# Per-layer parameter copies moved off the start of the layer on the Vector engine, and filler matmuls added on the Tensor engine around its waits

A Trainium2 kernel in raw Bass, reviewed for correctness before it was run.

## The reference

~~~python
import math
import jax, jax.numpy as jnp
from jax import lax
import numpy as np
D_MODEL = 1024
BATCH = 1
SEQ = 256
DEPTH = 2
CHUNK = 128
A_GROUPS = 4
A_GROUP_DIM = 128
A_WIDTH = A_GROUPS * A_GROUP_DIM
B_HEADS = 4
B_HEAD_DIM = 128
B_WIDTH = B_HEADS * B_HEAD_DIM
B_ROT = B_HEAD_DIM // 4
IDX_HEADS = 4
IDX_DIM = 64
IDX_ROT = IDX_DIM // 4
TOPK_MAX = 256
Q_BLOCK = 128
C_WIDTH = 512
CONV_WIDTH = 3
N_BRANCH = 3
D_IN = 2 * A_WIDTH + 3 * B_WIDTH + IDX_HEADS * IDX_DIM + IDX_DIM + IDX_HEADS + 3 * C_WIDTH + N_BRANCH * D_MODEL
N_GROUPS = 4
EXP_PER_GROUP = 8
N_EXPERTS = N_GROUPS * EXP_PER_GROUP
TOP_K_EXP = 2
D_FF_EXPERT = 512
MOE_BLOCK = 128
ROPE_THETA = 500000.0
EPS = 1e-6
NEG = -1e30
kernel_name = "hybrid_gmlp_dsa_shortconv_hiermoe"
def rms_norm(x, g):
    xf = x.astype(jnp.float32)
    y = xf * lax.rsqrt(jnp.mean(xf * xf, axis=-1, keepdims=True) + EPS)
    return (y * g.astype(jnp.float32)).astype(x.dtype)
def layer_norm_noaffine(x):
    xf = x.astype(jnp.float32)
    mu = jnp.mean(xf, axis=-1, keepdims=True)
    var = jnp.mean(jnp.square(xf - mu), axis=-1, keepdims=True)
    return ((xf - mu) * lax.rsqrt(var + EPS)).astype(x.dtype)
def partial_rope(x, positions, rot_dim):
    half = rot_dim // 2
    inv_freq = jnp.float32(ROPE_THETA) ** (-jnp.arange(half, dtype=jnp.float32) * 2.0 / rot_dim)
    ang = positions.astype(jnp.float32)[..., None] * inv_freq
    cos = jnp.cos(ang)[:, :, None, :].astype(x.dtype)
    sin = jnp.sin(ang)[:, :, None, :].astype(x.dtype)
    x1 = x[..., :half]
    x2 = x[..., half:rot_dim]
    rest = x[..., rot_dim:]
    return jnp.concatenate([x1 * cos - x2 * sin, x1 * sin + x2 * cos, rest], axis=-1)
def gmlp_spatial(u, v, ws, bs):
    bsz, s, _ = u.shape
    n = s // CHUNK
    u = jax.nn.gelu(u)
    v = layer_norm_noaffine(jax.nn.gelu(v))
    vc = v.reshape(bsz, n, CHUNK, A_GROUPS, A_GROUP_DIM)
    causal = jnp.tril(jnp.ones((CHUNK, CHUNK), dtype=bool))
    wsm = jnp.where(causal[None], ws, jnp.zeros_like(ws))
    vm = jnp.einsum('gts,bnsgc->bntgc', wsm, vc) + bs.T[None, None, :, :, None]
    return u * vm.reshape(bsz, s, A_WIDTH)
def dsa_attention(q, k, v, qi, ki, wi, positions):
    bsz, s, _ = q.shape
    nblk = s // Q_BLOCK
    n_sel = min(TOPK_MAX, s // 4)
    q = partial_rope(q.reshape(bsz, s, B_HEADS, B_HEAD_DIM), positions, B_ROT)
    k = partial_rope(k.reshape(bsz, s, B_HEADS, B_HEAD_DIM), positions, B_ROT)
    v = v.reshape(bsz, s, B_HEADS, B_HEAD_DIM)
    qi = partial_rope(qi.reshape(bsz, s, IDX_HEADS, IDX_DIM), positions, IDX_ROT)
    ki = partial_rope(ki.reshape(bsz, s, 1, IDX_DIM), positions, IDX_ROT)[:, :, 0]
    wi = wi * (IDX_HEADS ** -0.5)
    key_pos = jnp.arange(s, dtype=jnp.int32)
    def to_blocks(a):
        return a.reshape(bsz, nblk, Q_BLOCK, *a.shape[2:]).swapaxes(0, 1)
    def block(args):
        qb, qib, wib, blk = args
        t = blk * Q_BLOCK + jnp.arange(Q_BLOCK, dtype=jnp.int32)
        rel = jax.nn.relu(jnp.einsum('bthd,bsd->bths', qib, ki).astype(jnp.float32) * (IDX_DIM ** -0.5))
        score = jnp.einsum('bths,bth->bts', rel, wib.astype(jnp.float32))
        causal = key_pos[None, :] <= t[:, None]
        score = jnp.where(causal[None], score, NEG)
        _, sel = lax.top_k(score, n_sel)
        valid = sel <= t[None, :, None]
        kg = jax.vmap(lambda a, i: a[i])(k, sel)
        vg = jax.vmap(lambda a, i: a[i])(v, sel)
        logit = jnp.einsum('bthd,btkhd->bhtk', qb, kg).astype(jnp.float32) * (B_HEAD_DIM ** -0.5)
        logit = jnp.where(valid[:, None], logit, NEG)
        p = jax.nn.softmax(logit, axis=-1).astype(vg.dtype)
        return jnp.einsum('bhtk,btkhd->bthd', p, vg)
    out = lax.map(block, (to_blocks(q), to_blocks(qi), to_blocks(wi), jnp.arange(nblk, dtype=jnp.int32)))
    return out.swapaxes(0, 1).reshape(bsz, s, B_WIDTH)
def short_gated_conv(cb, cc, cx, conv_w):
    z = cc * cx
    s = z.shape[1]
    zp = jnp.pad(z, ((0, 0), (CONV_WIDTH - 1, 0), (0, 0)))
    y = conv_w[0] * zp[:, 0:s]
    for i in range(1, CONV_WIDTH):
        y = y + conv_w[i] * zp[:, i:i + s]
    return cb * y
def token_mixers(h, positions, w_in, ws, bs, conv_w, w_proj_a, w_proj_b, w_proj_c, w_out):
    bsz, s, _ = h.shape
    proj = h @ w_in
    sizes = [A_WIDTH, A_WIDTH, B_WIDTH, B_WIDTH, B_WIDTH, IDX_HEADS * IDX_DIM, IDX_DIM, IDX_HEADS,
             C_WIDTH, C_WIDTH, C_WIDTH, N_BRANCH * D_MODEL]
    cuts = [int(c) for c in np.cumsum(sizes)[:-1]]
    u, va, q, k, vb, qi, ki, wi, cb, cc, cx, gates = jnp.split(proj, cuts, axis=-1)
    ya = gmlp_spatial(u, va, ws, bs)
    yb = dsa_attention(q, k, vb, qi, ki, wi, positions)
    yc = short_gated_conv(cb, cc, cx, conv_w)
    g = jax.nn.sigmoid(gates.astype(jnp.float32)).astype(h.dtype).reshape(bsz, s, N_BRANCH, D_MODEL)
    merged = g[:, :, 0] * (ya @ w_proj_a) + g[:, :, 1] * (yb @ w_proj_b) + g[:, :, 2] * (yc @ w_proj_c)
    return merged @ w_out
def hier_moe(h, rg_w, rg_b, re_w, re_b, w_gate, w_up, w_down):
    bsz, s, d = h.shape
    t_tok = bsz * s
    xt = h.reshape(t_tok, d)
    glog = (xt @ rg_w + rg_b).astype(jnp.float32)
    gprob = jax.nn.softmax(glog, axis=-1)
    grp = jnp.argmax(glog, axis=-1).astype(jnp.int32)
    gw = jnp.take_along_axis(gprob, grp[:, None], axis=1)[:, 0]
    elog = (xt @ re_w + re_b).astype(jnp.float32).reshape(t_tok, N_GROUPS, EXP_PER_GROUP)
    el = jnp.take_along_axis(elog, grp[:, None, None], axis=1)[:, 0]
    tv, ti = lax.top_k(el, TOP_K_EXP)
    tw = jax.nn.softmax(tv, axis=-1) * gw[:, None]
    n_assign = t_tok * TOP_K_EXP
    eid = (grp[:, None] * EXP_PER_GROUP + ti).reshape(n_assign)
    wts = tw.reshape(n_assign)
    tok = jnp.repeat(jnp.arange(t_tok, dtype=jnp.int32), TOP_K_EXP)
    order = jnp.argsort(eid)
    eid_s, wts_s, tok_s = eid[order], wts[order], tok[order]
    counts = jnp.bincount(eid, length=N_EXPERTS)
    start = jnp.cumsum(counts) - counts
    padded = ((counts + MOE_BLOCK - 1) // MOE_BLOCK) * MOE_BLOCK
    pend = jnp.cumsum(padded)
    pstart = pend - padded
    dest = pstart[eid_s] + (jnp.arange(n_assign, dtype=jnp.int32) - start[eid_s])
    n_blocks = -(-n_assign // MOE_BLOCK) + N_EXPERTS
    n_rows = n_blocks * MOE_BLOCK
    buf_tok = jnp.zeros((n_rows,), jnp.int32).at[dest].set(tok_s)
    buf_w = jnp.zeros((n_rows,), jnp.float32).at[dest].set(wts_s)
    block_exp = jnp.minimum(jnp.searchsorted(pend, jnp.arange(n_blocks, dtype=jnp.int32) * MOE_BLOCK, side='right'),
                            N_EXPERTS - 1).astype(jnp.int32)
    def expert_block(args):
        tok_b, e = args
        xb = xt[tok_b]
        hid = jax.nn.silu(xb @ w_gate[e]) * (xb @ w_up[e])
        return hid @ w_down[e]
    yb = lax.map(expert_block, (buf_tok.reshape(n_blocks, MOE_BLOCK), block_exp))
    yb = yb.reshape(n_rows, d) * buf_w[:, None].astype(xt.dtype)
    out = jnp.zeros((t_tok, d), xt.dtype).at[buf_tok].add(yb)
    return out.reshape(bsz, s, d)
def setup_inputs(seed: int = 0) -> dict:
    key = jax.random.key(seed)
    ks = jax.random.split(key, 20)
    f32 = jnp.float32
    nrm = lambda k, shape, scale: jax.random.normal(k, shape, f32) * scale
    return {
        "x": nrm(ks[0], (BATCH, SEQ, D_MODEL), 1.0),
        "positions": jnp.broadcast_to(jnp.arange(SEQ, dtype=jnp.int32), (BATCH, SEQ)),
        "norm_mix_g": 1.0 + nrm(ks[1], (DEPTH, D_MODEL), 0.02),
        "norm_ffn_g": 1.0 + nrm(ks[2], (DEPTH, D_MODEL), 0.02),
        "norm_final_g": 1.0 + nrm(ks[3], (D_MODEL,), 0.02),
        "w_in": nrm(ks[4], (DEPTH, D_MODEL, D_IN), D_MODEL ** -0.5),
        "gmlp_ws": nrm(ks[5], (DEPTH, A_GROUPS, CHUNK, CHUNK), CHUNK ** -0.5),
        "gmlp_b": 1.0 + nrm(ks[6], (DEPTH, A_GROUPS, CHUNK), 0.02),
        "conv_w": nrm(ks[7], (DEPTH, CONV_WIDTH, C_WIDTH), CONV_WIDTH ** -0.5),
        "w_proj_a": nrm(ks[8], (DEPTH, A_WIDTH, D_MODEL), A_WIDTH ** -0.5),
        "w_proj_b": nrm(ks[9], (DEPTH, B_WIDTH, D_MODEL), B_WIDTH ** -0.5),
        "w_proj_c": nrm(ks[10], (DEPTH, C_WIDTH, D_MODEL), C_WIDTH ** -0.5),
        "w_out": nrm(ks[11], (DEPTH, D_MODEL, D_MODEL), D_MODEL ** -0.5),
        "router_group_w": nrm(ks[12], (DEPTH, D_MODEL, N_GROUPS), D_MODEL ** -0.5),
        "router_group_b": nrm(ks[13], (DEPTH, N_GROUPS), 0.01),
        "router_expert_w": nrm(ks[14], (DEPTH, D_MODEL, N_EXPERTS), D_MODEL ** -0.5),
        "router_expert_b": nrm(ks[15], (DEPTH, N_EXPERTS), 0.01),
        "expert_w_gate": nrm(ks[16], (DEPTH, N_EXPERTS, D_MODEL, D_FF_EXPERT), D_MODEL ** -0.5),
        "expert_w_up": nrm(ks[17], (DEPTH, N_EXPERTS, D_MODEL, D_FF_EXPERT), D_MODEL ** -0.5),
        "expert_w_down": nrm(ks[18], (DEPTH, N_EXPERTS, D_FF_EXPERT, D_MODEL), D_FF_EXPERT ** -0.5),
    }
def reference(x, positions, norm_mix_g, norm_ffn_g, norm_final_g, w_in, gmlp_ws, gmlp_b, conv_w,
              w_proj_a, w_proj_b, w_proj_c, w_out, router_group_w, router_group_b,
              router_expert_w, router_expert_b, expert_w_gate, expert_w_up, expert_w_down):
    for l in range(DEPTH):
        h = rms_norm(x, norm_mix_g[l])
        x = x + token_mixers(h, positions, w_in[l], gmlp_ws[l], gmlp_b[l], conv_w[l],
                             w_proj_a[l], w_proj_b[l], w_proj_c[l], w_out[l])
        h = rms_norm(x, norm_ffn_g[l])
        x = x + hier_moe(h, router_group_w[l], router_group_b[l], router_expert_w[l], router_expert_b[l],
                         expert_w_gate[l], expert_w_up[l], expert_w_down[l])
    return rms_norm(x, norm_final_g)
_drawn_inputs = setup_inputs
def setup_inputs(seed=0):
    import zlib
    import numpy as np
    out = dict(_drawn_inputs(seed))
    spreads = {}
    factors = {'norm_final_g': 3.0, 'gmlp_b': 3.575, 'router_group_b': 6.879, 'router_expert_b': 5.078}
    for name, (base, spread) in spreads.items():
        noise = np.random.default_rng([zlib.crc32(name.encode()), seed]).standard_normal(out[name].shape)
        drawn = base * np.exp(spread * noise) if base else spread * noise
        out[name] = __import__('jax').numpy.asarray(drawn.astype(out[name].dtype))
    for name, factor in factors.items():
        out[name] = (out[name] * factor).astype(out[name].dtype)
    return out
~~~

## The kernel before

This version passed the check below.

Parts that the change does not touch are left out, as marked.

~~~python
from contextlib import ExitStack
import numpy as np
import concourse.bass as bass
from concourse import mybir
P = 128
ALU = mybir.AluOpType
ACT = mybir.ActivationFunctionType
AX = mybir.AxisListType
F32 = mybir.dt.float32
F32R = mybir.dt.float32r
I32 = mybir.dt.int32
U32 = mybir.dt.uint32
ROPE_THETA = 500000.0
EPS = 1e-6
NEG = -1e30
TAKEN = -3e38
TWO_PI = 2.0 * np.pi
TWO_PI_HI = 6.28125
TWO_PI_MID = float(np.float32((TWO_PI - TWO_PI_HI) * 2**20 // 1 / 2**20))
TWO_PI_LO = TWO_PI - TWO_PI_HI - TWO_PI_MID
ROUND_MAGIC = 1.5 * 2.0**23
def build_trunk(nc, x_in, positions, norm_mix_g, norm_ffn_g, norm_final_g, w_in, gmlp_ws, gmlp_b, conv_w,
                w_proj_a, w_proj_b, w_proj_c, w_out, router_group_w, router_group_b,
                router_expert_w, router_expert_b, expert_w_gate, expert_w_up, expert_w_down, out):
    _, S, D = x_in.shape
    DEPTH, _, D_IN = w_in.shape
    NT = S // P
    KC = D // P
    HEADS, HD = 4, P
    WB = HEADS * HD
    IH, IDIM = 4, 64
    ROT = HD // 4 // 2
    IROT = IDIM // 4 // 2
    TOPK = min(256, S // 4)
    CONV = conv_w.shape[1]
    NG = router_group_w.shape[2]
    NE = router_expert_w.shape[2]
    EPG = NE // NG
    FF = expert_w_gate.shape[3]
    FC = FF // P
    BLK = 64
    QB = P // BLK
    MAIN_QUADS = NE // QB
    OVER_BLOCKS = (2 * S) // BLK
    TAB_BLOCKS = OVER_BLOCKS + QB
    MAX_QUADS = MAIN_QUADS + OVER_BLOCKS // QB
    assert (S, D, NT, KC, FC) == (256, 1024, 2, 8, 4) and TOPK % 8 == 0 and TOPK <= P
    LOGIT_SCALE = float(HD) ** -0.5
    IDX_SCALE = float(IDIM) ** -0.5
    IDX_W_SCALE = float(IH) ** -0.5
    N_ROUTE = NG + NE
    C_U, C_VA = 0, WB
    C_Q, C_K, C_V = 2 * WB, 3 * WB, 4 * WB
    C_QI = 5 * WB
    N_IDX = IH * IDIM + IDIM + IH
    C_CB = C_QI + N_IDX
    C_CC, C_CX = C_CB + WB, C_CB + 2 * WB
    C_GATE = C_CB + 3 * WB
    assert C_GATE + 3 * D == D_IN
    SLOTS = 12
    SLOT = 2048
    GROUPS = [C_QI, C_Q, C_K, C_V, C_VA, C_U, C_CX, C_CC, C_CB] + [C_GATE + WB * i for i in range(6)]
    G_QI, G_Q, G_K, G_V, G_VA, G_U, G_CX, G_CC, G_CB, G_GATE0 = range(10)
    N_IN = len(GROUPS)
    N_PROJ = 6
    MIX_SLOTS = 2 * N_IN + N_PROJ + 4
    MIX_RING = 7
    HIGHS = 4
    LOW_X = MIX_RING + HIGHS
    assert LOW_X == SLOTS - 1
    MIX_SPAN = -(-MIX_SLOTS // MIX_RING) * MIX_RING
    PAD = MIX_SPAN - MIX_SLOTS
    QUAD_SLOTS = 6 * QB
    STAGES = 6
    assert QUAD_SLOTS == SLOTS
    N_RESULTS = N_IN + N_PROJ + 2
    MIX_USES = [sum(1 for p in range(PAD, MIX_SPAN) if p % MIX_RING == s) if s < MIX_RING else 0 for s in range(SLOTS)]
    P_OUT = {(part, half): MIX_SPAN - 4 + 2 * part + half for part in range(2) for half in range(2)}
# ... lines 79 to 92 left out
    DVE_MIX = 118
    with ExitStack() as ctx:
        place = {}
        def sb(name, shape, dt=F32):
            place[name] = -(-nc.sbuf_base // 32) * 32, shape
            return ctx.enter_context(nc.sbuf_tensor(name, shape, dt))
# ... lines 99 to 101 left out
        def psum(name):
            return ctx.enter_context(nc.psum_tensor(name, [P, 2, 512], F32))
        def sem(name):
            return ctx.enter_context(nc.semaphore(name))
# ... lines 106 to 207 left out
        NBL = NE + TAB_BLOCKS
# ... lines 209 to 279 left out
        wsT_act = sem("wsT_act")
        route_exp = sem("route_exp")
        trig_act = sem("trig_act")
        selT_act = sem("selT_act")
        silu_act = sem("silu_act")
        hidT_act = sem("hidT_act")
        y_act = sem("y_act")
        setup_link = sem("setup_link")
        dve_link = sem("dve_link")
        quad_link = sem("quad_link")
        setup_done = sem("setup_done")
        layer_cols = sem("layer_cols")
        inv_dve = sem("inv_dve")
        rstd_dve = sem("rstd_dve")
        xn_dve = sem("xn_dve")
        hT_dve = sem("hT_dve")
        low_dve = sem("low_dve")
        branch_low_dve = sem("branch_low_dve")
        merged_low_dve = sem("merged_low_dve")
        dve_out = sem("dve_out")
        idx_roped = sem("idx_roped")
        q_roped = sem("q_roped")
        k_roped = sem("k_roped")
        score_dve = sem("score_dve")
        exp_args = sem("exp_args")
# ... lines 305 to 307 left out
        ycT_done = sem("ycT_done")
        merged_done = sem("merged_done")
        route_args = sem("route_args")
        members = sem("members")
        quads_known = sem("quads_known")
        over_known = sem("over_known")
        sel_done = sem("sel_done")
        xT_done = sem("xT_done")
        hid_done = sem("hid_done")
        y_dve = sem("y_dve")
        x_added = sem("x_added")
        final_done = sem("final_done")
        on_act = [n for n in range(N_RESULTS) if n <= G_U or G_GATE0 <= n < N_IN]
        on_dve = [n for n in range(N_RESULTS) if n not in on_act]
        N_SETUP = 10
        block = ctx.enter_context(nc.Block())
        def alone(eng):
            eng.sem_inc(passed)
        def slot(s, n):
            return ring[:, s % SLOTS, 0:n]
        def unit_slots(unit):
            return [PAD + 2 * unit, PAD + 2 * unit + 1]
        def high_and_low(p):
            return [ring_parts[:, s, 0:words_of(p)] for s in (MIX_RING + p % HIGHS, p % MIX_RING)]
        def mix_slot(p):
            return ring[:, p % MIX_RING, 0:words_of(p)]
        def sync_program(sp):
# ... lines 335 to 337 left out
            with sp.Fori(0, DEPTH) as l:
                if_known = l * 1 + 1
                sp.wait_ge(quads_known, if_known)
                alone(sp)
                done = sp.value_load(quads_i[0:1, bass.ds(l, 1)], min_val=0, max_val=DEPTH * MAX_QUADS)
                def load(src, s, words):
                    dst = ring[:, s, 0:words]
# ... lines 345 to 347 left out
                for p in range(PAD, MIX_SPAN):
                    if p - MIX_RING >= PAD:
                        sp.wait_ge(mixed, l * N_RESULTS + result_of(p - MIX_RING))
                    else:
                        sp.wait_ge(quad_freed, done * STAGES + 1 + (p % MIX_RING) // QB)
                    alone(sp)
                    i = p - PAD
                    if i < 2 * N_IN:
# ... lines 356 to 371 left out
                    if i == 2 * G_CX:
                        sp.dma_start(ws_raw[:, :, :], gmlp_ws.rearrange("l g t s -> l t g s")[
                            bass.ds(l, 1)].rearrange("l t g s -> t (l g) s")).then_inc(ws_landed, 16)
                        sp.dma_start(bs_row[0:1, :], gmlp_b.rearrange("l g t -> l (g t)")[
                            bass.ds(l, 1)]).then_inc(ws_landed, 16)
                def load_quad(g, experts):
                    for p in range(QUAD_SLOTS):
# ... lines 379 to 393 left out
                with sp.Fori(0, MAIN_QUADS) as i:
                    load_quad(done + i, [l * NE + i * QB + j for j in range(QB)])
                sp.wait_ge(quads_known, l + 2)
                sp.wait_ge(over_known, l + 1)
                alone(sp)
# ... lines 399 to 410 left out
        def small_loads(sp):
            with nc.allow_non_contiguous_dma(reason="256 positions and a few gains"):
                sp.dma_start(rows[0:DEPTH * KC, :], norm_mix_g.rearrange("l (c p) -> (l c) p", p=P)).then_inc(small_landed, 16)
                sp.dma_start(rows[DEPTH * KC:, :], conv_w.rearrange("l k (c p) -> (l k c) p", p=P)).then_inc(small_landed, 16)
                sp.dma_start(pos_i[:, :], positions.rearrange("a (t p) -> p (a t)", p=P)).then_inc(small_landed, 16)
                sp.dma_start(g_ffn_all[:, :, :], norm_ffn_g.rearrange("l (p c) -> p l c", c=KC)).then_inc(small_landed, 16)
                sp.dma_start(rg_all[:, :, :, :].rearrange("p l c n -> p l (c n)"),
                             router_group_w.rearrange("l (p c) n -> p l (c n)", c=KC)).then_inc(small_landed, 16)
                sp.dma_start(re_all[:, :, :, :].rearrange("p l c n -> p l (c n)"),
                             router_expert_w.rearrange("l (p c) n -> p l (c n)", c=KC)).then_inc(small_landed, 16)
                sp.dma_start(rgb_all[:, :, :].rearrange("p l n -> p (l n)"),
                             router_group_b.rearrange("(a l) n -> a (l n)", a=1).to_broadcast([P, DEPTH * NG])).then_inc(small_landed, 16)
                sp.dma_start(reb_all[:, :, :].rearrange("p l n -> p (l n)"),
                             router_expert_b.rearrange("(a l) n -> a (l n)", a=1).to_broadcast([P, DEPTH * NE])).then_inc(small_landed, 16)
        N_SMALL = 8
        def pool_program(pool):
            gp = nc.gpsimd
            gp.memset(ident[:, :], 0.0).then_inc(zeroed, 1)
            gp.memset(before[:, :], 0.0).then_inc(zeroed, 1)
            gp.memset(causal[:, :], 0.0).then_inc(zeroed, 1)
            gp.memset(ones[:, :], 1.0)
            gp.memset(z[:, :, :], 0.0)
# ... lines 433 to 449 left out
            with pool.Fori(0, DEPTH) as l:
                pool.wait_ge(wsT_act, l + 1)
                alone(pool)
                gp.affine_select(out=wsT[:, :, :], in_=wsT[:, :, :], compare_op=ALU.is_ge, fill=0.0, base=0,
                                 pattern=[[0, HEADS], [1, P]], channel_multiplier=-1).then_inc(tri_done, 1)
        def scalar_program(act):
# ... lines 456 to 461 left out
            with act.Fori(0, DEPTH) as l:
                act.wait_ge(quads_known, l + 1)
                alone(act)
                start = act.value_load(quads_i[0:1, bass.ds(l, 1)], min_val=0, max_val=DEPTH * MAX_QUADS)
                def norm(which, gain, permuted):
                    sqrt_table()
                    if which == 0:
                        act.wait_ge(x_landed, 16 * NT)
                        act.wait_ge(x_added, start * 2 + 1)
                    else:
                        act.wait_ge(dve_out, (l + 1) * len(on_dve))
                    sc.activation(xn[:, 0:D], x[:, 0, :], ACT.Square, accum_out=ss[:, 0:1]).then_inc(ss_act, 1)
                    if which == 0:
                        high(unit_slots(0)[0])
                    root_of(2 * which)
                    act.wait_ge(rstd_dve, l * 2 + which + 1)
                    dst = xn[:, 0:D]
                    src = x[:, 0, :]
                    if permuted:
                        dst = dst.rearrange("p (c q) -> p c q", c=KC)
                        src = src.rearrange("p (q c) -> p c q", c=KC)
                    sc.activation(dst, src, ACT.Copy, scale=rstd[:, 0:1]).then_inc(xn_act, 1)
                    if which == 0:
                        high(unit_slots(0)[1])
                    act.wait_ge(layer_cols, l + 1)
                    dst = hT_high if which == 0 else hT
                    for b in range(4) if which == 0 else (0, 2):
                        act.wait_ge(hT_ps, l * 8 + which * 4 + b + 1)
                        for c in range(2):
                            ins = sc.activation(dst[:, 2 * b + c, :], (psA, psB)[b // 2][:, b % 2, c * S:(c + 1) * S], ACT.Copy,
                                                scale=gain[:, 2 * b + c:2 * b + c + 1])
                        ins.then_inc(hT_act, 1)
                def high(*ps):
                    for p in ps:
                        s = p % MIX_RING
                        k = sum(1 for q in range(PAD, p + 1) if q % MIX_RING == s)
                        act.wait_ge(landed[s], l * (16 * MIX_USES[s]) + start * 16 + 16 * k)
# ... lines 499 to 508 left out
                def result(n):
                    act.wait_ge(mixed, l * N_RESULTS + n + 1)
                    return (psA, psB)[n % 2]
                norm(0, g_mix, False)
                high(*unit_slots(1))
                ps = result(G_QI)
# ... lines 515 to 535 left out
                act.wait_ge(qT_ps, l + 1)
                sc.activation(qT.rearrange("p (b h) s -> p b (h s)", b=2), psD[:, :, :], ACT.Copy).then_inc(qT_act, 1)
                sc.activation(vg[:, :, :], result(G_VA)[:, :, :], ACT.Gelu_apprx_tanh).then_inc(act_out, 1)
                high(*unit_slots(6))
# ... lines 540 to 557 left out
                act.wait_ge(ybT_ps, l + 1)
                sc.activation(ybT[:, :, :].rearrange("p (b h) s -> p b (h s)", b=2), psD[:, :, :], ACT.Copy).then_inc(ybT_act, 1)
                act.wait_ge(wsT_ps, l + 1)
                sc.activation(wsT[:, :, :].rearrange("p h s -> p (h s)"), psC[:, 0, :], ACT.Copy).then_inc(wsT_act, 1)
# ... lines 562 to 577 left out
                sc.activation(ex[:, :, :], ex[:, :, :], ACT.Exp).then_inc(route_exp, 1)
                act.wait_ge(quads_known, l + 2)
                alone(act)
                end = act.value_load(quads_i[0:1, bass.ds(l + 1, 1)], min_val=MAIN_QUADS, max_val=DEPTH * MAX_QUADS)
                with act.Fori(start, end) as g:
                    act.wait_ge(selT_ps, g + 1)
                    sc.activation(selwT.rearrange("p t n -> p (t n)"), psD[:, 1, 0:S], ACT.Copy).then_inc(selT_act, 1)
                    act.wait_ge(quad_freed, g * STAGES + STAGES + 3)
                    sc.activation(silu, psB[:, 0, :], ACT.Silu).then_inc(silu_act, 1)
                    act.wait_ge(hidT_ps, g + 1)
                    sc.activation(hidT.rearrange("p c n -> p (c n)"), psD[:, 0, :], ACT.Copy).then_inc(hidT_act, 1)
                    act.wait_ge(quad_freed, g * STAGES + 2 * STAGES)
                    sc.activation(y[:, 0, :], psC[:, 0, :], ACT.Copy).then_inc(y_act, 1)
            act.wait_ge(quads_known, DEPTH + 1)
            last = act.value_load(quads_i[0:1, DEPTH:DEPTH + 1], min_val=MAIN_QUADS, max_val=DEPTH * MAX_QUADS)
            sqrt_table()
# ... lines 594 to 597 left out
        def vector_program(dve):
# ... lines 599 to 604 left out
            setup(v.memset(quads_f[:, :], 0.0))
            v.memset(quads_i[:, :], 0).then_inc(quads_known, 1)
            v.memset(total[:, :], 0.0).then_inc(x_added, 1)
            dve.wait_ge(small_landed, 16 * N_SMALL)
# ... lines 609 to 625 left out
            dve.wait_ge(cols_ps, 1)
            v.tensor_copy(cols[:, :], psD[:, 1, 0:cols.shape[1]]).then_inc(setup_done, 1)
            dve.wait_ge(setup_done, 1)
            def variance(src, scale, step):
# ... lines 630 to 637 left out
            with dve.Fori(0, DEPTH) as l:
                linked = [0]
                def link(ins, wait_alone=False):
                    linked[0] += 1
                    ins.then_inc(dve_link, 1)
                    dve.wait_ge(dve_link, l * DVE_MIX + linked[0])
                    if wait_alone:
                        alone(dve)
                def low(*ps):
                    for p in ps:
                        dve.wait_ge(high_act, l * MIX_SLOTS + p - PAD + 1)
                        high_part, low_part = high_and_low(p)
                        v.tensor_tensor(low_part, mix_slot(p), high_part, ALU.subtract).then_inc(low_dve, 1)
                def norm(which, gain, permuted):
                    link(v.tensor_tensor_reduce(xn[:, D:2 * D], x[:, 1, :], x[:, 1, :], 1.0, 0.0, ALU.mult, ALU.add, ss[:, 1:2]))
                    dve.wait_ge(ss_act, l * 2 + which + 1)
                    variance(ss[:, :], 1.0 / D, link)
                    newton_step(l * 3 + 2 * which + 1, link).then_inc(rstd_dve, 1)
                    dve.wait_ge(rstd_dve, l * 2 + which + 1)
                    dst, src = xn[:, D:2 * D], x[:, 1, :]
                    if permuted:
                        dst = dst.rearrange("p (c q) -> p c q", c=KC)
                        src = src.rearrange("p (q c) -> p c q", c=KC)
                    v.tensor_scalar(dst, src, rstd[:, 1:2], None, ALU.mult).then_inc(xn_dve, 1)
                    if which == 0:
                        low(*unit_slots(0))
                        for b in range(4):
                            dve.wait_ge(hT_act, l * 6 + b + 1)
                            for c in range(2):
                                m = 2 * b + c
                                ins = v.scalar_tensor_tensor(hT_low[:, m, :], (psA, psB)[b // 2][:, b % 2, c * S:(c + 1) * S],
                                                             gain[:, m:m + 1], hT_high[:, m, :], ALU.mult, ALU.subtract)
                            ins.then_inc(hT_dve, 1)
                        low(*unit_slots(1))
                        return
                    for b, ps in ((1, psA), (3, psB)):
                        dve.wait_ge(hT_ps, l * 8 + which * 4 + b + 1)
                        v.tensor_tensor(hT[:, 2 * b:2 * b + 2, :], ps[:, 1, :].rearrange("p (c s) -> p c s", c=2),
                                        gain[:, 2 * b:2 * b + 2].unsqueeze(2).to_broadcast([P, 2, S]), ALU.mult).then_inc(hT_dve, 1)
                def result(n):
                    dve.wait_ge(mixed, l * N_RESULTS + n + 1)
                    return (psA, psB)[n % 2]
                v.tensor_copy(w_conv[:, :], cols[:, bass.ds(l * (4 * CONV) + DEPTH * KC, 4 * CONV)])
                v.tensor_copy(g_ffn[:, :], g_ffn_all[:, bass.ds(l, 1), :].rearrange("p l c -> p (l c)"))
                v.tensor_copy(r_w[:, :, 0:NG], rg_all[:, bass.ds(l, 1), :, :].rearrange("p l c n -> p (l c) n"))
                v.tensor_copy(r_w[:, :, NG:], re_all[:, bass.ds(l, 1), :, :].rearrange("p l c n -> p (l c) n"))
                v.tensor_copy(r_b[:, 0:NG], rgb_all[:, bass.ds(l, 1), :].rearrange("p l n -> p (l n)"))
                v.tensor_copy(r_b[:, NG:], reb_all[:, bass.ds(l, 1), :].rearrange("p l n -> p (l n)"))
                v.tensor_copy(g_mix[:, :], cols[:, bass.ds(l * KC, KC)]).then_inc(layer_cols, 1)
                dve.wait_ge(layer_cols, l + 1)
                dve.wait_ge(quads_known, l + 1)
                alone(dve)
                start = dve.value_load(quads_i[0:1, bass.ds(l, 1)], min_val=0, max_val=DEPTH * MAX_QUADS)
                dve.wait_ge(x_landed, 16 * NT)
                norm(0, g_mix, False)
                def rope(view, cos_t, sin_t, heads, half):
                    n = NT * heads * half
                    t4 = [tmp[:, i * n:(i + 1) * n].rearrange("p (t h i) -> p t h i", t=NT, h=heads) for i in range(4)]
                    x1, x2 = view[:, :, :, 0:half], view[:, :, :, half:2 * half]
                    cb = cos_t.unsqueeze(2).to_broadcast([P, NT, heads, half])
                    sb_ = sin_t.unsqueeze(2).to_broadcast([P, NT, heads, half])
                    v.tensor_tensor(t4[0], x1, cb, ALU.mult)
                    v.tensor_tensor(t4[1], x2, sb_, ALU.mult)
                    v.tensor_tensor(t4[2], x1, sb_, ALU.mult)
                    link(v.tensor_tensor(t4[3], x2, cb, ALU.mult))
# ... lines 703 to 718 left out
                for b, terms, nk in ((0, p0, P), (1, rel, S)):
                    limit = causal[:, S - nk:S]
                    dve.wait_ge(rel_act, l * 2 + b + 1)
                    for h in range(IH):
# ... lines 723 to 773 left out
                yc = tmp[:, :].rearrange("p (m s) -> p m s", m=4)
                for k in range(CONV):
                    for m in range(4):
                        wk = w_conv[:, k * 4 + m:k * 4 + m + 1]
                        if k == 0:
                            ins = v.tensor_scalar(yc[:, m, :], z[:, m, 0:S], wk, None, ALU.mult)
                        else:
                            ins = v.scalar_tensor_tensor(yc[:, m, :], z[:, m, k:k + S], wk, yc[:, m, :], ALU.mult, ALU.add)
                    link(ins)
                ps = result(G_CB)
                v.tensor_tensor(ycT[:, :, :].rearrange("p (b m) s -> p b (m s)", b=2), ps[:, :, :],
                                tmp[:, :].rearrange("p (b n) -> p b n", b=2), ALU.mult).then_inc(dve_out, 1)
                low(*unit_slots(10))
                dve.wait_ge(ybT_act, l + 1)
                v.tensor_tensor(yb_low.rearrange("p (b h) s -> p b (h s)", b=2), psD[:, :, :],
                                ybT[:, :, :].rearrange("p (b h) s -> p b (h s)", b=2), ALU.subtract).then_inc(branch_low_dve, 1)
                dve.wait_ge(branch_act, l * 2 + 1)
                v.tensor_tensor(branch_low[2][:, :, :], ycT[:, :, :], branch_high[2][:, :, :], ALU.subtract).then_inc(branch_low_dve, 1)
                low(*unit_slots(11))
                dve.wait_ge(vm_ps, l + 1)
                dve.wait_ge(act_out, l * len(on_act) + 1 + on_act.index(G_U))
                uu = uT[:, :, :].rearrange("p (b h) s -> p b (h s)", b=2)
                v.tensor_tensor(uu, uu, psC[:, :, :], ALU.mult).then_inc(yaT_done, 1)
                low(*unit_slots(12))
                dve.wait_ge(branch_act, l * 2 + 2)
                v.tensor_tensor(branch_low[0][:, :, :], uT[:, :, :], ya_high, ALU.subtract).then_inc(branch_low_dve, 1)
                for unit in range(13, 17):
                    low(*unit_slots(unit))
                def merged_part(half):
                    dve.wait_ge(merged_act, l * 2 + half + 1)
                    part = slice(4 * half, 4 * half + 4)
                    v.tensor_tensor(merged_low[:, part, :], merged[:, part, :], merged_high[:, part, :],
                                    ALU.subtract).then_inc(merged_low_dve, 1)
                dve.wait_ge(act_out, (l + 1) * len(on_act))
                for half in range(2):
                    dst = merged[:, 4 * half:4 * half + 4, :].rearrange("p (b h) s -> p b (h s)", b=2)
                    t2 = tmp[:, :].rearrange("p (b n) -> p b n", b=2)
                    for branch in range(3):
                        n = N_IN + 3 * half + branch
                        gate = gates[:, 2 * branch + half].rearrange("p (b h) s -> p b (h s)", b=2)
                        v.tensor_tensor(dst if branch == 0 else t2, result(n)[:, :, :], gate, ALU.mult).then_inc(dve_out, 1)
                        dve.wait_ge(dve_out, l * len(on_dve) + 1 + on_dve.index(n))
                        if branch:
# ... lines 817 to 861 left out
                link(ins)
                v.tensor_tensor(ex[:, :, NG:NG + 1], etop[:, :, 1:2], etop[:, :, 0:1], ALU.subtract).then_inc(route_args, 1)
                link(v.tensor_copy(eidx[:, :, :], etop_i[:, :, 0:2]))
                for k, oh in ((0, oh0), (1, oh1)):
# ... lines 866 to 897 left out
                link(v.scalar_tensor_tensor(quads_f[:, :], total[:, :], float(MAIN_QUADS), quads_f[:, :], ALU.add, ALU.add))
                v.tensor_copy(quads_i[:, bass.ds(l + 1, 1)], quads_f[:, :]).then_inc(quads_known, 1)
                def gathered(g):
                    dve.wait_ge(gather_ps, g + l + 1)
# ... lines 902 to 920 left out
                def overflow_tables():
# ... lines 922 to 935 left out
                    for t in range(NT):
# ... lines 937 to 940 left out
                        link(v.tensor_reduce(wt_tab[:, t, NE:], over2, AX.X, ALU.add))
                dve.wait_ge(quads_known, l + 2)
                alone(dve)
                end = dve.value_load(quads_i[0:1, bass.ds(l + 1, 1)], min_val=MAIN_QUADS, max_val=DEPTH * MAX_QUADS)
# ... lines 945 to 968 left out
        def tensor_program(pe):
            te = nc.tensor
            pe.wait_ge(consts, 3)
            pe.wait_ge(small_landed, 16 * N_SMALL)
            n_rows = rows.shape[0]
            te.transpose(psD[:, 1, 0:n_rows], rows[:, :], ident[0:n_rows, 0:n_rows]).then_inc(cols_ps, 1)
            with pe.Fori(0, DEPTH) as l:
                pe.wait_ge(quads_known, l + 1)
                alone(pe)
                done = pe.value_load(quads_i[0:1, bass.ds(l, 1)], min_val=0, max_val=DEPTH * MAX_QUADS)
                def split(p):
                    pe.wait_ge(low_dve, l * MIX_SLOTS + p - PAD + 1)
                    return [w.rearrange("p (c n) -> p c n", c=4) for w in high_and_low(p)]
                TERMS = ((0, 0), (0, 1), (1, 0))
                def product(o, xs, ws, weights_stationary, start, stop):
                    for i, (a, b) in enumerate(TERMS):
                        first, second = (ws[b], xs[a]) if weights_stationary else (xs[a], ws[b])
                        ins = te.matmul(o, first, second, start=start and i == 0, stop=stop and i == len(TERMS) - 1)
                    return ins
                def free_result(n):
                    if n < 2:
                        return
                    if n - 2 in on_act:
                        pe.wait_ge(act_out, l * len(on_act) + 1 + on_act.index(n - 2))
                    else:
                        pe.wait_ge(dve_out, l * len(on_dve) + 1 + on_dve.index(n - 2))
                def norm_transposes(which):
                    pe.wait_ge(xn_act, l * 2 + which + 1)
                    pe.wait_ge(xn_dve, l * 2 + which + 1)
                    for b in range(4):
                        ps = (psA, psB)[b // 2]
                        for c in range(2):
                            for t in range(NT):
                                o = t * D + (2 * b + c) * P
                                ins = te.transpose(ps[:, b % 2, c * S + t * P:c * S + t * P + P], xn[:, o:o + P], ident[:, :])
                        ins.then_inc(hT_ps, 1)
                def group(g):
                    token_major = g in (G_QI, G_Q, G_K, G_V, G_VA)
                    n = N_IDX if g == G_QI else WB
                    ps = (psA, psB)[g % 2]
                    w = [split(p) for p in unit_slots(g)]
                    if g == G_QI:
                        pe.wait_ge(hT_dve, l * 6 + 2)
                    free_result(g)
                    for m in range(NT if token_major else 4):
                        for c in range(KC):
                            ends = c == 0, c == KC - 1
                            if g == G_QI and m == 0 and c in (4, 6):
                                pe.wait_ge(hT_dve, l * 6 + c // 2 + 1)
                            if token_major:
                                ins = product(ps[:, m, 0:n], [h[:, c, m * P:(m + 1) * P] for h in (hT_high, hT_low)],
                                              [wp[:, c % 4, :] for wp in w[c // 4]], False, *ends)
                            else:
                                ins = product(ps[:, m // 2, (m % 2) * S:(m % 2 + 1) * S], [h[:, c, :] for h in (hT_high, hT_low)],
                                              [wp[:, c % 4, m * P:(m + 1) * P] for wp in w[c // 4]], True, *ends)
                    ins.then_inc(mixed, 1)
                def index_transposes():
                    pe.wait_ge(idx_roped, l + 1)
                    for a in range(3):
                        for t in range(NT):
                            o = psC[:, 0, a * S + t * P:a * S + t * P + P] if a < 2 else psC[:, 1, t * P:t * P + P]
                            ins = te.transpose(o, idx[:, t, a * P:(a + 1) * P], ident[:, :])
                    ins.then_inc(idxT_ps, 1)
# ... lines 1032 to 1096 left out
                group(G_V)
                head_transposes(q_tok, psD, q_roped, lambda: pe.wait_ge(rel_act, l * 2 + 1), qT_ps)
                group(G_VA)
                head_transposes(k_tok, psC, k_roped, lambda: pe.wait_ge(rel_act, l * 2 + 2), kT_ps)
# ... lines 1101 to 1113 left out
                for k in range(N_PROJ):
# ... lines 1115 to 1121 left out
                    for m in range(4):
                        for c in range(4):
                            ins = product((psA, psB)[n % 2][:, m // 2, (m % 2) * S:(m % 2 + 1) * S],
                                          [part[:, c, :] for part in (branch_high[branch], branch_low[branch])],
                                          [wp[:, c, m * P:(m + 1) * P] for wp in w], True, c == 0, c == 3)
                    ins.then_inc(mixed, 1)
                for part in range(2):
# ... lines 1129 to 1140 left out
                        if part == 1:
                            ins.then_inc(mixed, 1)
                norm_transposes(1)
                for c in range(KC):
                    if c % 4 == 0:
                        pe.wait_ge(hT_act, l * 6 + 4 + c // 4 + 1)
                    if c % 4 == 2:
                        pe.wait_ge(hT_dve, l * 6 + 4 + c // 4 + 1)
                    for t in range(NT):
                        ins = te.matmul(psC[:, t, 0:N_ROUTE], hT[:, c, t * P:(t + 1) * P], r_w[:, c, :],
                                        start=c == 0, stop=c == KC - 1)
                ins.then_inc(route_ps, 1)
                pe.wait_ge(members, l + 1)
                for o, w, t, start, stop in ((0, before_r, 0, True, True), (1, ones_r, 0, True, False), (1, before_r, 1, False, True),
                                             (2, ones_r, 0, True, False), (2, ones_r, 1, False, True)):
                    ins = te.matmul(psD[:, 0, o * NE:(o + 1) * NE], w[:, :], member[:, t, :], start=start, stop=stop)
                ins.then_inc(rank_ps, 1)
                def expert_arrived(g, p):
                    s = p % SLOTS
                    pe.wait_ge(landed[s], l * (16 * MIX_USES[s]) + g * 16 + 16 * (MIX_USES[s] + 1))
                def gather(b):
                    for c in range(4 * b, 4 * b + 4):
                        for t in range(NT):
                            o = t * D + c * P
                            ins = te.matmul(psA[:, b, (c % 4) * P:(c % 4 + 1) * P], xn[:, o:o + P],
                                            sel[:, t].rearrange("p j n -> p (j n)"), start=t == 0, stop=t == NT - 1)
                    return ins
                def gate_up(g, k):
# ... lines 1169 to 1171 left out
                    for c in range(4):
                        for j in range(QB):
                            w = slot(k * QB + j, SLOT).rearrange("p (c n) -> p c n", c=4)
                            ins = te.matmul(psB[j * BLK:(j + 1) * BLK, o, :], xT[:, 4 * half + c, j * BLK:(j + 1) * BLK], w[:, c, :],
                                            start=half == 0 and c == 0, stop=half == 1 and c == 3)
                    ins.then_inc(quad_freed, 1)
                def down(g, k):
                    for j in range(QB):
                        expert_arrived(g, (4 + k) * QB + j)
                    for c in range(2):
                        for n in range(2):
                            for j in range(QB):
                                w = slot((4 + k) * QB + j, SLOT).rearrange("p (c n) -> p c n", c=2)
                                ins = te.matmul(psC[j * BLK:(j + 1) * BLK, n, :], hidT[:, 2 * k + c, j * BLK:(j + 1) * BLK],
                                                w[:, c, n * 512:(n + 1) * 512], start=k == 0 and c == 0, stop=k == 1 and c == 1)
                    ins.then_inc(quad_freed, 1)
                def scatter(g, t):
                    if t == 0:
                        pe.wait_ge(selT_act, g + 1)
                        pe.wait_ge(y_act, g + 1)
                        pe.wait_ge(y_dve, g + 1)
                    else:
                        pe.wait_ge(x_added, g * 2 + 2)
                    for n in range(2):
                        ins = te.matmul(psA[:, n, :], selwT[:, t, :], y[:, n, :], start=True, stop=True)
                    ins.then_inc(scatter_ps[t], 1)
                def pair(g, first):
# ... lines 1199 to 1205 left out
                    for t in range(NT):
                        ins = te.transpose(psD[:, 1, t * P:(t + 1) * P], selw[:, t].rearrange("p j n -> p (j n)"), ident[:, :])
                    ins.then_inc(selT_ps, 1)
                    gate_up(g, 2)
                    gate_up(g, 3)
                    pe.wait_ge(sel_done, g + l + 2)
                    pe.wait_ge(x_added, g * 2 + 1)
                    gather(0)
                    pe.wait_ge(hid_done, g + 1)
                    for c in range(FC):
                        ins = te.transpose(psD[:, 0, c * P:(c + 1) * P], hid[:, c::FC], ident[:, :])
                    ins.then_inc(hidT_ps, 1)
                    gather(1).then_inc(gather_ps, 1)
                    pe.wait_ge(hidT_act, g + 1)
                    for k in range(2):
                        down(g, k)
                pe.wait_ge(sel_done, done + l + 1)
                gather(0)
                gather(1).then_inc(gather_ps, 1)
                pe.wait_ge(quads_known, l + 2)
                alone(pe)
                end = pe.value_load(quads_i[0:1, bass.ds(l + 1, 1)], min_val=MAIN_QUADS, max_val=DEPTH * MAX_QUADS)
                pair(done, True)
                with pe.Fori(done + 1, end) as g:
                    pair(g, False)
                for t in range(NT):
                    scatter(end - 1, t)
        TRIG_READY = 11
        final_link = sem("final_link")
# ... lines 1235 to 1249 left out
_INS = ['x', 'positions', 'norm_mix_g', 'norm_ffn_g', 'norm_final_g', 'w_in', 'gmlp_ws', 'gmlp_b', 'conv_w',
        'w_proj_a', 'w_proj_b', 'w_proj_c', 'w_out', 'router_group_w', 'router_group_b',
        'router_expert_w', 'router_expert_b', 'expert_w_gate', 'expert_w_up', 'expert_w_down']
def kernel(**inputs):
# ... lines 1254 to 1257 left out
    for name in _INS:
        a = np.ascontiguousarray(inputs[name])
        arrays[f"in_{name}_dram"] = a
        args.append(nc.dram_tensor(f"in_{name}_dram", a.shape, mybir.dt.from_np(a.dtype), kind="ExternalInput").ap())
    shape = tuple(inputs['x'].shape)
    args.append(nc.dram_tensor("out_0_dram", shape, F32, kind="ExternalOutput").ap())
# ... lines 1264 to 1267 left out
~~~

## The change

The change shortens the head of each layer. The Vector engine now starts the mixer norm at once and copies the layer's gains, convolution taps and router weights only after its half of the normalised rows is written, with `layer_cols` for the mixer gain and a new `layer_params` for the rest. Its load of the starting quad number moves to a later point of the layer. The Tensor engine gets `keep_warm`, bursts of throwaway matmuls into the second bank of `psD`, so that its clock stays up through the norms, the routing and the wait for the first selection.

~~~diff
--- before.py
+++ after.py
@@ -288,8 +288,9 @@
         dve_link = sem("dve_link")
         quad_link = sem("quad_link")
         setup_done = sem("setup_done")
         layer_cols = sem("layer_cols")
+        layer_params = sem("layer_params")
         inv_dve = sem("inv_dve")
         rstd_dve = sem("rstd_dve")
         xn_dve = sem("xn_dve")
         hT_dve = sem("hT_dve")
@@ -316,8 +317,9 @@
         hid_done = sem("hid_done")
         y_dve = sem("y_dve")
         x_added = sem("x_added")
         final_done = sem("final_done")
+        WARM = (28, 20, 12, 8)
         on_act = [n for n in range(N_RESULTS) if n <= G_U or G_GATE0 <= n < N_IN]
         on_dve = [n for n in range(N_RESULTS) if n not in on_act]
         N_SETUP = 10
         block = ctx.enter_context(nc.Block())
@@ -482,9 +484,9 @@
                         src = src.rearrange("p (q c) -> p c q", c=KC)
                     sc.activation(dst, src, ACT.Copy, scale=rstd[:, 0:1]).then_inc(xn_act, 1)
                     if which == 0:
                         high(unit_slots(0)[1])
-                    act.wait_ge(layer_cols, l + 1)
+                    act.wait_ge(layer_cols if which == 0 else layer_params, l + 1)
                     dst = hT_high if which == 0 else hT
                     for b in range(4) if which == 0 else (0, 2):
                         act.wait_ge(hT_ps, l * 8 + which * 4 + b + 1)
                         for c in range(2):
@@ -647,8 +649,16 @@
                     for p in ps:
                         dve.wait_ge(high_act, l * MIX_SLOTS + p - PAD + 1)
                         high_part, low_part = high_and_low(p)
                         v.tensor_tensor(low_part, mix_slot(p), high_part, ALU.subtract).then_inc(low_dve, 1)
+                def parameters():
+                    v.tensor_copy(g_mix[:, :], cols[:, bass.ds(l * KC, KC)]).then_inc(layer_cols, 1)
+                    v.tensor_copy(w_conv[:, :], cols[:, bass.ds(l * (4 * CONV) + DEPTH * KC, 4 * CONV)])
+                    v.tensor_copy(g_ffn[:, :], g_ffn_all[:, bass.ds(l, 1), :].rearrange("p l c -> p (l c)"))
+                    v.tensor_copy(r_w[:, :, 0:NG], rg_all[:, bass.ds(l, 1), :, :].rearrange("p l c n -> p (l c) n"))
+                    v.tensor_copy(r_w[:, :, NG:], re_all[:, bass.ds(l, 1), :, :].rearrange("p l c n -> p (l c) n"))
+                    v.tensor_copy(r_b[:, 0:NG], rgb_all[:, bass.ds(l, 1), :].rearrange("p l n -> p (l n)"))
+                    v.tensor_copy(r_b[:, NG:], reb_all[:, bass.ds(l, 1), :].rearrange("p l n -> p (l n)")).then_inc(layer_params, 1)
                 def norm(which, gain, permuted):
                     link(v.tensor_tensor_reduce(xn[:, D:2 * D], x[:, 1, :], x[:, 1, :], 1.0, 0.0, ALU.mult, ALU.add, ss[:, 1:2]))
                     dve.wait_ge(ss_act, l * 2 + which + 1)
                     variance(ss[:, :], 1.0 / D, link)
@@ -659,8 +669,11 @@
                         dst = dst.rearrange("p (c q) -> p c q", c=KC)
                         src = src.rearrange("p (q c) -> p c q", c=KC)
                     v.tensor_scalar(dst, src, rstd[:, 1:2], None, ALU.mult).then_inc(xn_dve, 1)
                     if which == 0:
+                        parameters()
+                    if which == 0:
+                        dve.wait_ge(layer_params, l + 1)
                         low(*unit_slots(0))
                         for b in range(4):
                             dve.wait_ge(hT_act, l * 6 + b + 1)
                             for c in range(2):
@@ -676,19 +689,8 @@
                                         gain[:, 2 * b:2 * b + 2].unsqueeze(2).to_broadcast([P, 2, S]), ALU.mult).then_inc(hT_dve, 1)
                 def result(n):
                     dve.wait_ge(mixed, l * N_RESULTS + n + 1)
                     return (psA, psB)[n % 2]
-                v.tensor_copy(w_conv[:, :], cols[:, bass.ds(l * (4 * CONV) + DEPTH * KC, 4 * CONV)])
-                v.tensor_copy(g_ffn[:, :], g_ffn_all[:, bass.ds(l, 1), :].rearrange("p l c -> p (l c)"))
-                v.tensor_copy(r_w[:, :, 0:NG], rg_all[:, bass.ds(l, 1), :, :].rearrange("p l c n -> p (l c) n"))
-                v.tensor_copy(r_w[:, :, NG:], re_all[:, bass.ds(l, 1), :, :].rearrange("p l c n -> p (l c) n"))
-                v.tensor_copy(r_b[:, 0:NG], rgb_all[:, bass.ds(l, 1), :].rearrange("p l n -> p (l n)"))
-                v.tensor_copy(r_b[:, NG:], reb_all[:, bass.ds(l, 1), :].rearrange("p l n -> p (l n)"))
-                v.tensor_copy(g_mix[:, :], cols[:, bass.ds(l * KC, KC)]).then_inc(layer_cols, 1)
-                dve.wait_ge(layer_cols, l + 1)
-                dve.wait_ge(quads_known, l + 1)
-                alone(dve)
-                start = dve.value_load(quads_i[0:1, bass.ds(l, 1)], min_val=0, max_val=DEPTH * MAX_QUADS)
                 dve.wait_ge(x_landed, 16 * NT)
                 norm(0, g_mix, False)
                 def rope(view, cos_t, sin_t, heads, half):
                     n = NT * heads * half
@@ -789,8 +791,11 @@
                                 ybT[:, :, :].rearrange("p (b h) s -> p b (h s)", b=2), ALU.subtract).then_inc(branch_low_dve, 1)
                 dve.wait_ge(branch_act, l * 2 + 1)
                 v.tensor_tensor(branch_low[2][:, :, :], ycT[:, :, :], branch_high[2][:, :, :], ALU.subtract).then_inc(branch_low_dve, 1)
                 low(*unit_slots(11))
+                dve.wait_ge(quads_known, l + 1)
+                alone(dve)
+                start = dve.value_load(quads_i[0:1, bass.ds(l, 1)], min_val=0, max_val=DEPTH * MAX_QUADS)
                 dve.wait_ge(vm_ps, l + 1)
                 dve.wait_ge(act_out, l * len(on_act) + 1 + on_act.index(G_U))
                 uu = uT[:, :, :].rearrange("p (b h) s -> p b (h s)", b=2)
                 v.tensor_tensor(uu, uu, psC[:, :, :], ALU.mult).then_inc(yaT_done, 1)
@@ -991,9 +996,13 @@
                     if n - 2 in on_act:
                         pe.wait_ge(act_out, l * len(on_act) + 1 + on_act.index(n - 2))
                     else:
                         pe.wait_ge(dve_out, l * len(on_dve) + 1 + on_dve.index(n - 2))
+                def keep_warm(n):
+                    for _ in range(n):
+                        te.matmul(psD[:, 1, 0:S], ident[:, :], causal[:, :], start=True, stop=True)
                 def norm_transposes(which):
+                    keep_warm(WARM[which])
                     pe.wait_ge(xn_act, l * 2 + which + 1)
                     pe.wait_ge(xn_dve, l * 2 + which + 1)
                     for b in range(4):
                         ps = (psA, psB)[b // 2]
@@ -1149,8 +1158,9 @@
                     for t in range(NT):
                         ins = te.matmul(psC[:, t, 0:N_ROUTE], hT[:, c, t * P:(t + 1) * P], r_w[:, c, :],
                                         start=c == 0, stop=c == KC - 1)
                 ins.then_inc(route_ps, 1)
+                keep_warm(WARM[2])
                 pe.wait_ge(members, l + 1)
                 for o, w, t, start, stop in ((0, before_r, 0, True, True), (1, ones_r, 0, True, False), (1, before_r, 1, False, True),
                                              (2, ones_r, 0, True, False), (2, ones_r, 1, False, True)):
                     ins = te.matmul(psD[:, 0, o * NE:(o + 1) * NE], w[:, :], member[:, t, :], start=start, stop=stop)
@@ -1218,8 +1228,9 @@
                     gather(1).then_inc(gather_ps, 1)
                     pe.wait_ge(hidT_act, g + 1)
                     for k in range(2):
                         down(g, k)
+                keep_warm(WARM[3])
                 pe.wait_ge(sel_done, done + l + 1)
                 gather(0)
                 gather(1).then_inc(gather_ps, 1)
                 pe.wait_ge(quads_known, l + 2)
~~~

## The check

The check is the build for the chip, then a run in the instruction-level simulator with its race detector on. The run must end, and the outputs must be finite and agree with the reference within bounds. The ways it can end:

A. it passes
B. a data race: two accesses to the same memory (SBUF, PSUM or DRAM) that nothing orders, a PSUM bank conflict among them
C. a semaphore race: a wait that different increments can meet, or an increment or clear that is not ordered with a wait and can change what the wait sees
D. deadlock or hang: instructions wait on each other for ever, whether the build finds the cycle, the simulator stops, or the run times out
E. NaN or inf turns up in an output or on the way
F. wrong values: finite, but they differ from the reference by more than the check allows
G. a read of memory that was never written or still holds another tile's data, or an access out of bounds
H. the build refuses the kernel: no space, an operand or instruction that the hardware rules do not allow, or a check of the builder such as low-precision accumulation
I. the chip stops the program with an error

## The review, before the run

**`psD` bank 1 at the start of layer 0 (least trusted).** `keep_warm` writes `psD[:, 1, 0:S]`, which is 256 columns on all partitions. `norm_transposes` calls it before its waits on `xn_act` and `xn_dve`.

In setup the same bank holds live data. PE runs `te.transpose(psD[:, 1, 0:n_rows], rows[:, :], ...).then_inc(cols_ps, 1)`. The Vector engine later runs `v.tensor_copy(cols[:, :], psD[:, 1, 0:cols.shape[1]]).then_inc(setup_done, 1)`. The width is DEPTH·KC + DEPTH·4·CONV = 16 + 24 = 40 columns, all inside the 256 that are overwritten.

For the order, PE needs a wait that follows the copy. After the transpose, the visible PE code waits only on `quads_known >= 1`. That first increment comes from `v.memset(quads_i[:, :], 0).then_inc(quads_known, 1)`, which the Vector engine issues before its `small_landed` wait and so before the copy. No visible PE line waits on `setup_done`.

Before the change, the `xn_dve` wait preceded all later PE writes and covered the copy, since the Vector engine reaches `xn_dve` only after `setup_done`. The 28 new matmuls stand ahead of that wait. They can therefore overwrite the transposed gains before or while they are read. That is an unordered PE write against a Vector read, and a same-bank PSUM collision as the Trainium skill's PSUM page describes it. If the matmuls won, `cols` would hold mask values and the gains would be wrong. The detector should object before any output is compared. Only an unseen wait ahead of the `norm_transposes(0)` call could close this.

**`x[:, 1, :]` at the start of layer 1.** The old `dve.wait_ge(layer_cols, l + 1)` followed Vector copies issued after the last residual adds, so it also drained those adds. Now `norm(0)` begins with a `tensor_tensor_reduce` over `x[:, 1, :]`, preceded only by the `x_landed` wait, which was satisfied long before. Unless the unseen end of the quad loop waits on `x_added`, this is a same-engine read after write without a semaphore. The VectorE page says the drain does not make that safe, and the kernel's own `link` calls assume the same. This is a second suspicion of the same kind.

**Other `keep_warm` sites.**
- Layer 1, first burst: the last user of bank 1 is `selT`, read by ACT. `scatter(end - 1, 0)` waits `selT_act`, so it is ordered.
- Second burst: `psD` held `ybT`, read by ACT (`ybT_act`) and the Vector engine (`branch_low_dve`). The projections consume both products, so PE should already have waited.
- Third and fourth bursts: ranks use bank 0 and the filler uses bank 1. The next `selT` transposes are on the same engine.
- `ident` and `causal`: `consts >= 3` very likely covers both, as three `zeroed` memsets precede it. `causal` spans S columns, and 256 fp32 columns fit a bank. A finite mask times 0 or 1 stays finite.

**Parameter copies.**
- `g_mix`: `layer_cols` rises once per layer, and ACT waits `l + 1` before using it.
- `g_ffn`: ACT waits `layer_params` in the second norm.
- Vector use of the gains follows `dve.wait_ge(layer_params, l + 1)`, whose increment is on the last copy. This covers `g_mix` and `w_conv` too.
- `r_w` for PE is ordered through `hT_dve`, which follows that wait.
- Layer 1 overwrites happen after the layer 0 readers have been waited on.

**Deadlock.** ACT's square, `ss_act`, the root and the Vector scaling do not need `layer_cols`. The `hT` copy does, and the Vector engine raises it right after `xn_dve`. No cycle.

**`start` moved.** `quads_i` is written by the Vector engine, and the new load keeps its `quads_known` wait. The visible code between the two places does not use it.

A 2%, B 89%, C 1%, D 1%, E 1%, F 4%, G 1%, H 1%, I 0%.

Forecast: B.

## The result

The version failed with a data race.

~~~text
PsumBankConflict: PSUM bank conflict (core 0): DVE READ(psD) and the earlier PE WRITE(psD) both use PSUM bank 7, partitions 0-31, and nothing orders them: the earlier instruction is PE instruction #12 and engine DVE is only synchronized with PE instructions through #1. Two engines may not access one 2048-byte PSUM bank within the same 32-partition quadrant at the same time, reads included and whether or not their bytes overlap (here partitions 0-127 on PE and 0-127 on DVE): the bank is one single-ported RAM per partition and the hardware does not arbitrate. On trn2 the NEFF runs to completion and NRT reports TRAINIUM_NC_ERROR_TYPE_PSUM_COLLISION (NRT_EXEC_COMPLETED_WITH_ERR, code 1004), a colliding read can return corrupted data and a colliding Activation or DVE write is mostly dropped; measured for every pairing of a PE write, an Activation read or write and a DVE read or write in one block, clean across quadrants and across banks. Order the two with a semaphore wait, or put them on different banks. (neuron-cc's scheduler fences such pairs, in a pass concourse does not run; Tile serializes the accesses to each PSUM bank.)
Prior Instruction I-2323 :  PE Matmult out=[dt.float32@psD_set+512:[[1024, 128], [1, 256]]] in=[dt.float32@causal_set:[[256, 128], [1, 256]], dt.float32@ident_set:[[128, 128], [1, 128]]] start_tensor_calc=True stop_tensor_calc=True tile_size=(128, 128) tile_position=(0, 0) 
Current Instruction I-1170 : DVE TensorCopy wait:S[cols_ps]>=1 out=[dt.float32@cols_set:[[40, 128], [1, 40]]] in=[dt.float32@psD_set+512:[[1024, 128], [1, 40]]]  update:S[setup_done]++1
~~~

## The repair

A later version passed the same check. Against the failing version:

~~~diff
--- before.py
+++ after.py
@@ -971,18 +971,19 @@
             for t in range(NT):
                 v.scalar_tensor_tensor(xn[:, t * D:(t + 1) * D], x[:, t, :], rstd[:, t:t + 1], gfin[:, :],
                                        ALU.mult, ALU.mult).then_inc(final_done, 1)
         def tensor_program(pe):
             te = nc.tensor
             pe.wait_ge(consts, 3)
             pe.wait_ge(small_landed, 16 * N_SMALL)
             n_rows = rows.shape[0]
             te.transpose(psD[:, 1, 0:n_rows], rows[:, :], ident[0:n_rows, 0:n_rows]).then_inc(cols_ps, 1)
+            pe.wait_ge(setup_done, 1)
             with pe.Fori(0, DEPTH) as l:
                 pe.wait_ge(quads_known, l + 1)
                 alone(pe)
                 done = pe.value_load(quads_i[0:1, bass.ds(l, 1)], min_val=0, max_val=DEPTH * MAX_QUADS)
                 def split(p):
                     pe.wait_ge(low_dve, l * MIX_SLOTS + p - PAD + 1)
                     return [w.rearrange("p (c n) -> p c n", c=4) for w in high_and_low(p)]
                 TERMS = ((0, 0), (0, 1), (1, 0))
                 def product(o, xs, ws, weights_stationary, start, stop):
~~~

## Why

**Fault.** `keep_warm` writes a PSUM bank whose setup contents the Vector engine may not yet have read.

Setup uses `psD[:, 1, ...]` as a staging place. PE fills it with `te.transpose(psD[:, 1, 0:n_rows], rows[:, :], ident[0:n_rows, 0:n_rows]).then_inc(cols_ps, 1)`. The Vector engine empties it with `v.tensor_copy(cols[:, :], psD[:, 1, 0:cols.shape[1]]).then_inc(setup_done, 1)`. `cols_ps` orders the copy behind the transpose. Nothing in the failing version tells PE that the copy is done before PE's first filler.

Before the change the order came indirectly. In `norm_transposes(0)` PE waited for `xn_dve`, and the Vector engine raises `xn_dve` only inside the layer loop, after `dve.wait_ge(setup_done, 1)`. That wait preceded the next PE write to the bank.

The change puts `keep_warm(WARM[which])` ahead of both `xn` waits. In trip `l = 0` PE therefore passes these points:

- `consts` and `small_landed`, before the transpose.
- `pe.wait_ge(quads_known, l + 1)`, met at 1 by the `quads_i` memset, which the Vector engine issues before its own `small_landed` wait.
- 28 matmuls to `psD[:, 1, 0:S]`.

None of the three waits depends on the copy. Some lines before the call are left out, but the run shows that they do not order the pair either.

**The message.** The prior instruction writes `psD_set+512` with 256 columns from `causal` and `ident`, so it is a filler matmul. The current one is the `TensorCopy` of 40 columns that waits `S[cols_ps]>=1` and updates `setup_done`. Offset 512 with 512 columns per half is the second half of `psD`, named bank 7 here. "DVE is only synchronized with PE instructions through #1" fits a Vector engine whose latest PE wait is `cols_ps`. The filler is PE instruction #12, beyond that point.

This is more than two accesses sharing a bank. Columns 0 to 39 are a subset of columns 0 to 255, so the filler overwrites the very data that the copy wants. Moving the filler to other columns of the bank would not clear the message, which says it applies "whether or not their bytes overlap".

**Repair.** One line: `pe.wait_ge(setup_done, 1)`, between the transpose and the loop. The copy raises `setup_done` on completion, and PE's stream is in order, so every filler in every trip now follows the read. There is no cycle: the transpose and its `cols_ps` increment stand before the new wait in PE's code, and the copy needs nothing later from PE. This cures the fault, since it orders the overwriting matmuls behind the read that they would disturb. It runs once, outside the loop, and leaves all four bursts in place.

The repair touches nothing else. `parameters()`, `layer_params`, the moved `start` load and the other three `keep_warm` sites stay as they were in a version that passed, so none of them needed changing for the check.

**Not settled.** The run stopped at the conflict, so no wrong gain was observed. The mapping of #1 and #12 to source lines, beyond the two instructions printed, is inferred. What orders the layer 1 read of `x[:, 1, :]` behind the last residual add is not visible in the printed lines; the detector accepted it in the later version. Whether the bursts gain any time is not shown.

## On a chip

Yes, it could do harm: the page on PSUM in the Trainium skill says that an overlapping PE write and Vector read of one bank and quadrant raise `PSUM_COLLISION`, end with status 1004 and can give the reader wrong data. Without an overlap in time, a filler that lands before the copy leaves columns of `causal` in `cols`, which feeds `g_mix` and `w_conv`; this follows from the code. Whether PE gets there first on a chip was not run.

## The review in hindsight

The forecast was right and named the pair the tool reported. The deciding step was to list the waits between PE's setup transpose and the first filler and to find "No visible PE line waits on `setup_done`", together with seeing that `quads_known >= 1` comes from a memset ahead of the copy. The count of 40 columns inside 256 matches the access patterns in the message.

One suspicion was not borne out by the check. The review called the layer 1 read of `x[:, 1, :]` "a second suspicion of the same kind". The repair leaves those lines alone and the later version passed, so the check found no such race. The review did make it conditional on the end of the quad loop, which is left out, so this is a matter of weight rather than a wrong deduction.

## What to carry to other kernels

When work is moved ahead of a wait, or new work is inserted there, list every earlier access that the wait was covering, including one-time setup outside the loop. A filler matmul is still a PSUM write: even if nobody uses its result, no other engine may read or write its bank in the quadrants it covers while it runs, and the data it overwrites must no longer be needed. Check the first trip separately, because the previous user of the bank may be setup code that no loop semaphore orders.
